# A change to a kernel

A Trainium2 kernel in raw Bass. Each change is traced through the code before it is run; then its result is given, and at the end why.

## The inputs

From the reference program:

~~~python
D_MODEL = 1024
BATCH = 1
SEQ = 256
DEPTH = 2
ATTN_WIDTH = D_MODEL // 2
HEAD_DIM = 64
N_ATTN_HEADS = ATTN_WIDTH // HEAD_DIM
DILATED_PATTERNS = ((128, 1), (512, 4), (2048, 16))
REL_BUCKETS = 32
REL_MAX_DISTANCE = 1024
SSM_WIDTH = D_MODEL - ATTN_WIDTH
SSM_GROUP = 16
SSM_GROUPS = SSM_WIDTH // SSM_GROUP
SSM_STATE = 64
STEP_MIN = 1e-3
STEP_MAX = 1e-1
PEER_HEADS = 8
PEER_KEYS = 128
PEER_EXPERTS = PEER_KEYS * PEER_KEYS
PEER_QUERY_DIM = 128
PEER_TOPK = 16
PEER_CHUNK = 128
EPS = 1e-6
NEG_INF = -1e30
kernel_name = "hybrid_dilated_attn_s5_peer_encoder"
_drawn_inputs = setup_inputs
def setup_inputs(seed: int = 0) -> dict:
    key = jax.random.key(seed)
    ks = jax.random.split(key, 24)
    f32 = jnp.float32
    def nrm(k, shape, scale):
        return jax.random.normal(k, shape, f32) * scale
    mix_in = 3 * ATTN_WIDTH + SSM_WIDTH
    ssm_shape = (DEPTH, 2, SSM_GROUPS, SSM_STATE)
    return {
        "x": nrm(ks[0], (BATCH, SEQ, D_MODEL), 1.0),
        "w_in": nrm(ks[1], (DEPTH, D_MODEL, mix_in), D_MODEL ** -0.5),
        "w_out": nrm(ks[2], (DEPTH, D_MODEL, D_MODEL), D_MODEL ** -0.5),
        "rel_bias": nrm(ks[3], (REL_BUCKETS, N_ATTN_HEADS), 0.5),
        "g_attn": 1.0 + nrm(ks[4], (DEPTH, ATTN_WIDTH), 0.05),
        "g_ssm": 1.0 + nrm(ks[5], (DEPTH, SSM_WIDTH), 0.05),
        "norm_mix": 1.0 + nrm(ks[6], (DEPTH, D_MODEL), 0.05),
        "norm_ffn": 1.0 + nrm(ks[7], (DEPTH, D_MODEL), 0.05),
        "lam_re": -0.5 + nrm(ks[8], ssm_shape, 0.01),
        "lam_im": math.pi * jnp.arange(SSM_STATE, dtype=f32) + nrm(ks[9], ssm_shape, 0.01),
        "log_step": jax.random.uniform(ks[10], (DEPTH, 2, SSM_GROUPS), f32,
                                       minval=math.log(STEP_MIN), maxval=math.log(STEP_MAX)),
        "b_re": nrm(ks[11], (DEPTH, 2, SSM_GROUPS, SSM_STATE, SSM_GROUP), (2 * SSM_GROUP) ** -0.5),
        "b_im": nrm(ks[12], (DEPTH, 2, SSM_GROUPS, SSM_STATE, SSM_GROUP), (2 * SSM_GROUP) ** -0.5),
        "c_re": nrm(ks[13], (DEPTH, 2, SSM_GROUPS, SSM_GROUP, SSM_STATE), (2 * SSM_STATE) ** -0.5),
        "c_im": nrm(ks[14], (DEPTH, 2, SSM_GROUPS, SSM_GROUP, SSM_STATE), (2 * SSM_STATE) ** -0.5),
        "d_skip": nrm(ks[15], (DEPTH, SSM_WIDTH), 1.0),
        "w_glu": nrm(ks[16], (DEPTH, SSM_WIDTH, 2 * SSM_WIDTH), SSM_WIDTH ** -0.5),
        "w_query": nrm(ks[17], (DEPTH, D_MODEL, PEER_HEADS * PEER_QUERY_DIM), D_MODEL ** -0.5),
        "sub_keys": nrm(ks[18], (DEPTH, 2, PEER_HEADS, PEER_KEYS, PEER_QUERY_DIM // 2),
                         (PEER_QUERY_DIM // 2) ** -0.5),
        "expert_u": nrm(ks[19], (DEPTH, PEER_EXPERTS, D_MODEL), D_MODEL ** -0.5),
        "expert_v": nrm(ks[20], (DEPTH, PEER_EXPERTS, D_MODEL), PEER_HEADS ** -0.5),
        "norm_final": 1.0 + nrm(ks[21], (D_MODEL,), 0.05),
    }
def setup_inputs(seed=0):
    import zlib
    import numpy as np
    out = dict(_drawn_inputs(seed))
    spreads = {}
    factors = {}
    for name, (base, spread) in spreads.items():
        noise = np.random.default_rng([zlib.crc32(name.encode()), seed]).standard_normal(out[name].shape)
        drawn = base * np.exp(spread * noise) if base else spread * noise
        out[name] = __import__('jax').numpy.asarray(drawn.astype(out[name].dtype))
    for name, factor in factors.items():
        out[name] = (out[name] * factor).astype(out[name].dtype)
    return out
~~~

## The kernel

This version passes the check below. Parts that the changes do not touch are left out, as marked.

~~~python
import concourse.bass as bass
from concourse import mybir
from contextlib import ExitStack
F32 = mybir.dt.float32
F32R = mybir.dt.float32r
U32 = mybir.dt.uint32
ALU = mybir.AluOpType
ACT = mybir.ActivationFunctionType
AX = mybir.AxisListType
P = 128
D = 1024
S = 256
DEPTH = 2
AW = 512
HD = 64
NH = 8
NQ = 4
# ... lines 18 to 23 stand in the diff
EPS = 1e-6
ROUND = 12582912.0
# ... lines 26 to 48 left out
def encoder(nc, x, w_in, w_out, w_glu, w_query, keys, expert_u, expert_v, rel_bias, gains,
            norm_final, ssm_par, ssm_b, ssm_c, consts, bucket_rows, out):
    ctx = ExitStack()
    with ctx:
        def sb(name, shape, dt=F32):
            return ctx.enter_context(nc.sbuf_tensor(name, shape, dt))
# ... lines 55 to 61 left out
        g_mix, g_ffn, g_cat, d_skip = gain[:, 0:8], gain[:, 8:16], gain[:, 16:24], gain[:, 24:28]
# ... lines 63 to 69 left out
        w_hl = [sb(f"w_hl{i}", [P, 2, S], F32R) for i in range(2)]
        u_raw = [sb(f"u_raw{i}", [P, DC, P]) for i in range(2)]
        v_raw_all = sb("v_raw", [P, 2 * D])
# ... lines 73 to 78 stand in the diff
                for rows in (w_hl[0][:, :, :], w_hl[1][:, :, :], act_w[:, :, :])]
        early_hl = [u_hl[0][:, :, :, :], u_hl[1][:, :, :, :]] + [
            v_hl[i][:, :, :].rearrange("p r (k n) -> p r k n", k=DC) for i in range(2)]
        iota_ps_cols = slice(S, S + PK)
        early_raw = [u_raw[i][:, :, :].rearrange("p k n -> p (k n)") for i in range(2)] + v_raw
        arena = sb("arena", [P, PK * S])
        gates = arena[:, :].rearrange("p (c t) -> p c t", t=S)
        at = [0]
        def take(words):
            at[0] += words
            assert at[0] <= PK * S
            return arena[:, at[0] - words:at[0]]
# ... lines 91 to 100 left out
        attn = take(TT * AW).rearrange("p (a n) -> p a n", a=TT)
        bias_f = take(NH * 3 * P)
        FIRST_READ = -(-at[0] // S)
        bias = bias_f.rearrange("p (h n) -> p h n", h=NH)
        big = at[0]
        tab = take(2 * NT * S).rearrange("p (s n t) -> p s n t", s=2, n=NT)
        turn_f = take(2 * 2 * S)
        turn = turn_f.rearrange("p (s r t) -> p s r t", s=2, r=2)
# ... lines 109 to 122 stand in the diff
        angle_t = probs_f.rearrange("p (n j) -> p n j", j=32)
        pT = take(2 * S).rearrange("p (s a t) -> p s a t", s=2, a=TT)
        yT = take(4 * S).rearrange("p (k t) -> p k t", k=4)
        ysum = take(2 * S).rearrange("p (s t) -> p s t", s=2)
        angle = take(NQ * NT * 32).rearrange("p (n j) -> p n j", j=32)
        par = take(3 * 32).rearrange("p (k n) -> p k n", k=3)
        sm = take(24 * 32).rearrange("p (k n) -> p k n", k=24)
        stat = take(32)
# ... lines 131 to 159 left out
        xb = xs
        gfin = arena[:, TT * D:TT * D + D]
# ... lines 162 to 167 stand in the diff
        s_const = sem("s_const")
        s_memset = sem("s_memset")
# ... lines 170 to 177 left out
        s_bias = sem("s_bias")
        s_layer = sem("s_layer")
# ... lines 180 to 185 left out
        s_p2 = sem("s_p2")
# ... lines 187 to 192 left out
        s_b_ld = [sem(f"s_b_ld{i}") for i in range(2)]
        s_c_ld = sem("s_c_ld")
        s_c_tmp = sem("s_c_tmp")
        s_proj = sem("s_proj")
        s_u_sb = sem("s_u_sb")
        s_qk_sb = sem("s_qk_sb")
        s_v_sb = sem("s_v_sb")
        s_turns = sem("s_turns")
        s_tab = sem("s_tab")
        s_c = sem("s_c")
        s_bu = sem("s_bu")
        s_pp = sem("s_pp")
        s_drive = sem("s_drive")
        s_state = sem("s_state")
        s_outs = sem("s_outs")
        s_outc = sem("s_outc")
        s_y = sem("s_y")
        s_ysum = sem("s_ysum")
        s_yT = sem("s_yT")
        s_score = sem("s_score")
        s_max = sem("s_max")
        s_exp = sem("s_exp")
        s_ptr = sem("s_ptr")
        s_pT = sem("s_pT")
        s_pv = sem("s_pv")
        s_attn = sem("s_attn")
# ... lines 219 to 248 left out
        s_u_ld = [sem(f"s_u_ld{i}") for i in range(2)]
        s_v_ld = [sem(f"s_v_ld{i}") for i in range(2)]
        s_vu_ld = [sem(f"s_vu_ld{i}") for i in range(2)]
        s_uv_ld = [sem(f"s_uv_ld{i}") for i in range(2)]
        s_u_hi = sem("s_u_hi")
        s_v_hi = sem("s_v_hi")
        s_u_lo = sem("s_u_lo")
        s_v_lo = sem("s_v_lo")
        s_u_mm = sem("s_u_mm")
        s_v_mm = sem("s_v_mm")
        s_gelu = sem("s_gelu")
# ... lines 260 to 265 left out
        def col(ap, i, n=1):
            return ap[:, bass.ds(i, n)]
        def over(ap, n):
            return ap.unsqueeze(1).broadcast_to([ap.shape[0], n, ap.shape[1]])
        @block.sync
        def _(sp):
# ... lines 272 to 278 left out
            def load_u(l, c, s):
                sp.dma_start(u_raw[s][:, :, :], expert_u[bass.ds(l * PK + c, 1), :, :]
                             .rearrange("o p n -> (o p) n").rearrange("p (k n) -> p k n", k=DC)).then_inc(s_u_ld[s], 16)
# ... lines 282 to 310 left out
            def layer(l, more):
# ... lines 312 to 314 left out
                with sp.Fori(0, NQ - 1) as q:
# ... lines 316 to 321 left out
                    sp.sem_inc(s_w_free, 1)
                    load_w(it + 1, 0, 2, s_w_qk)
                    sp.wait_ge(s_c_tmp, 1 + it + 1)
# ... lines 325 to 327 left out
                load_b(l * NQ + NQ - 1, 0)
                load_b(l * NQ + NQ - 1, 1)
# ... lines 330 to 344 stand in the diff
                    ih = l * PH + h
                    sp.dma_start(wq_slot[:, s, :, :], w_query[bass.ds(ih, 1), :, :]
                                 .rearrange("o p n -> (o p) n").rearrange("p (k n) -> p k n", k=DC))\
# ... lines 348 to 350 left out
                def next_u(c, s):
                    sp.wait_ge(s_u_lo, l * PK + c - 1)
# ... lines 353 to 402 left out
                with sp.Fori(0, (PK - EARLY - AHEAD - 10) // 2) as i:
                    for s in range(2):
                        next_v(i * 2 + s + EARLY + 10, s)
# ... lines 406 to 419 stand in the diff
            sp.wait_ge(s_layer, 1 + DEPTH)
            sp.dma_start(gfin, norm_final.partition_broadcast(P)).then_inc(s_gfin, 16)
# ... lines 422 to 425 left out
        def _(pe):
# ... lines 427 to 431 left out
            def transposes(src, a, sem_done):
# ... lines 433 to 437 left out
            with pe.Fori(0, DEPTH) as l:
# ... lines 439 to 442 left out
                def project(q, kind, lo, hi):
                    it = l * NQ + q
                    if lo == 0 and kind == 3:
                        pe.wait_ge(s_w_u, 16 * (it + 1))
                        pe.wait_ge(s_v_sb, 1 + it)
                    if lo == 0 and kind == 0:
                        pe.wait_ge(s_w_qk, 16 * (it + 1))
                        pe.wait_ge(s_qk_sb, 1 + it)
                    if lo == 0 and kind == 2:
                        pe.wait_ge(s_w_v, 16 * (it + 1))
                        pe.wait_ge(s_u_sb, it + 1)
                    if kind == 2:
                        for a in range(lo, hi):
                            for k in range(DC):
                                m = pe.matmul(ps[:, 1, a * P:(a + 1) * P], hT[:, k, a * P:(a + 1) * P],
                                              w_slot[:, 2, k, :], start=(k == 0), stop=(k == DC - 1))
                    else:
                        bank, o = {3: (1, S), 0: (0, 0), 1: (0, S)}[kind]
                        for k in range(lo, hi):
                            m = pe.matmul(ps[:, bank, o:o + S], w_slot[:, kind, k, :], hT[:, k, :],
# ... lines 463 to 500 stand in the diff
                                      kT[head * HD:(head + 1) * HD, :], start=False, stop=True)
                    m.then_inc(s_score, 1)
                def prob_transposes(q, head):
                    it = l * NQ + q
                    pe.wait_ge(s_exp, it * 2 + head + 1)
                    pe.wait_ge(s_pT, 1 + it * 2 + head)
# ... lines 507 to 513 stand in the diff
                    it = l * NQ + q
                    pe.wait_ge(s_v_sb, 1 + it + 1)
                    pe.wait_ge(s_pT, 1 + it * 2 + head + 1)
                    for a in range(TT):
                        s = 2 * head + a
                        for b in range(TT):
                            m = pe.matmul(ps[:, 2, s * HD:(s + 1) * HD], pT[:, a, b, :],
                                          v_sb[:, b, head * HD:(head + 1) * HD],
# ... lines 522 to 554 stand in the diff
                for a in range(TT):
                    for half in range(2):
# ... lines 557 to 582 left out
                def up(c, hl, bank, o):
                    n = l * PK + c
                    pe.wait_ge(s_u_lo, n + 1)
                    terms = ((0, 0), (0, 1), (1, 0))
# ... lines 587 to 681 left out
        def _(act):
            AHEAD_BANK = (6, 6, 7, 7, 4, 4, 5, 5)
            AHEAD_HALF = (0, 1, 0, 1, 0, 1, 0, 1)
            def fenced(func=ACT.Copy):
                act.activation(fence[0:1, 0:1], fence[0:1, 1:2], func)
# ... lines 687 to 696 left out
            with act.Fori(0, DEPTH) as l:
                table_of(ACT.Sqrt)
                act.wait_ge(s_layer, 1 + l)
                for a in range(TT):
# ... lines 701 to 703 left out
                    act.activation(stat[:, 2 + a:3 + a], stat[:, a:a + 1], ACT.Sqrt, bias=eps_c,
                                   scale=1.0 / D).then_inc(s_rms, 1)
                act.wait_ge(s_par, 16 * (l + 1))
                act.activation(sm[:, 0, :], par[:, 2, :], ACT.Exp).then_inc(s_p1, 1)
                act.wait_ge(s_p2, l + 1)
                act.activation(sm[:, 3, :], sm[:, 2, :], ACT.Exp)
                act.activation(sm[:, 9, :], sm[:, 7, :], ACT.Sin, scale=TWO_PI_BELOW)
                act.activation(sm[:, 8, :], sm[:, 7, :], ACT.Abs)
# ... lines 712 to 720 stand in the diff
                    act.activation(tab[:, 1, tiles, :], tab[:, 1, tiles, :], ACT.Sin, scale=-TWO_PI_BELOW,
                                   bias=half_pi_c).then_inc(s_tab, 1)
                def copy_u(q):
                    act.drain()
# ... lines 725 to 731 stand in the diff
                    act.activation(qT, ps[:, 0, 0:S], ACT.Copy, scale=HD ** -0.5)
                    act.activation(kT, ps[:, 0, S:2 * S], ACT.Copy).then_inc(s_qk_sb, 1)
                def copy_v(q):
                    act.wait_ge(s_proj, 3 + 3 * (l * NQ + q) + 3)
                    act.wait_ge(s_pv, 1 + l * NQ + q)
                    act.activation(v_sb, ps[:, 1, 0:S].rearrange("p (a n) -> p a n", a=TT), ACT.Copy)\
                        .then_inc(s_v_sb, 1)
# ... lines 739 to 784 stand in the diff
                for a in range(TT):
# ... lines 786 to 792 left out
                    act.activation(stat[:, 20 + 2 * a:22 + 2 * a], stat[:, 16 + 2 * a:18 + 2 * a], ACT.Sqrt,
                                   bias=eps_c, scale=1.0 / AW).then_inc(s_rms, 1)
                def high_u(c, s, nth):
                    act.wait_ge(s_u_ld[s], 16 * (l * U_LD + nth + 1))
                    act.wait_ge(s_u_mm, 2 + l * PK + c - 1)
                    act.activation(u_hl[s][:, 0, :, :], u_raw[s][:, :, :], ACT.Copy).then_inc(s_u_hi, 1)
# ... lines 799 to 894 left out
                def late(i, j, ups):
# ... lines 896 to 909 left out
            act.wait_ge(s_layer, 1 + DEPTH)
# ... lines 911 to 915 left out
            act.activation(stat[:, 2:4], stat[:, 0:2], ACT.Sqrt, bias=eps_c, scale=1.0 / D).then_inc(s_rms, 1)
        @block.vector
        def _(dve):
            dve.memset(rel_sb, 1.0).then_inc(s_relones, 1)
            dve.memset(fence[:, :], 0.0)
            dve.memset(eps_c, EPS)
# ... lines 922 to 933 stand in the diff
                return dve.tensor_tensor(o, a, b, op)
            with dve.Fori(0, DEPTH) as l:
# ... lines 936 to 941 left out
                def gained(dst, a, g, transposed, count, done):
                    for j in range(2):
                        dve.wait_ge(transposed, count + 2 * a + j + 1)
                        tt(dst[:, 4 * j:4 * j + 4, a * P:(a + 1) * P],
                           ps[:, 2 * a + j, :].rearrange("p (c t) -> p c t", c=4),
                           g[:, 4 * j:4 * j + 4].unsqueeze(2).broadcast_to([P, 4, P]), ALU.mult).then_inc(done, 1)
# ... lines 948 to 953 left out
                theta, sig, mag, turns, whole, phi = (sm[:, i, :] for i in (1, 2, 3, 4, 5, 7))
# ... lines 955 to 975 left out
                n_all = NQ * NT
# ... lines 977 to 983 left out
                tt(angle, angle, angle_t, ALU.subtract)
                dve.drain()
# ... lines 986 to 1000 stand in the diff
                    dve.drain()
                    tt(tab[:, 0, tiles, :], tab[:, 0, tiles, :], tab[:, 1, tiles, :], ALU.subtract)\
                        .then_inc(s_turns, 1)
                def two(j, n):
# ... lines 1005 to 1012 stand in the diff
                    tt(turn[:, s, :, :], src, two(1, n), ALU.mult)
                    tt(turn2[:, s, :, :], src, two(0, n), ALU.mult).then_inc(s_pp, 1)
# ... lines 1015 to 1066 stand in the diff
                tt(re, mag, cos, ALU.mult)
                tt(im, mag, sin, ALU.mult)
# ... lines 1069 to 1087 left out
                dve.tensor_scalar(nf_re, f_re, -1.0, None, ALU.mult)
                dve.drain()
# ... lines 1090 to 1099 stand in the diff
                    dve.wait_ge(s_rms, 6 * l + 2 + a + 1)
                    r = 20 + 2 * a
                    dve.reciprocal(stat[:, r:r + 2], stat[:, r:r + 2])
# ... lines 1103 to 1106 left out
                def add_x(a, half):
                    dve.wait_ge(s_wo, 4 * l + 2 * a + half + 1)
# ... lines 1109 to 1266 left out
        def _(pool):
            def tt(o, a, b, op):
                return pool.tensor_tensor(o, a, b, op)
            def low_early(l, c, k):
                pool.wait_ge(s_u_hi, l * PK + c + 1)
                tt(early_hl[k][:, 1, :, :], early_raw[k].rearrange("p (k n) -> p k n", k=DC),
                   early_hl[k][:, 0, :, :].bitcast(F32), ALU.subtract).then_inc(s_u_lo, 1)
            def low_ahead(l, j):
                pool.wait_ge(s_u_hi, l * PK + EARLY + j + 1)
                tt(early_hl[j % 4][:, 1, :, :], u_raw[j % 2][:, :, :],
                   early_hl[j % 4][:, 0, :, :].bitcast(F32), ALU.subtract).then_inc(s_u_lo, 1)
            with pool.Fori(0, DEPTH) as l:
# ... lines 1279 to 1285 stand in the diff
                    pool.wait_ge(s_c_ld, 16 * (it + 1))
                    pool.wait_ge(s_c, 1 + it)
                    tt(fence[:, 3:4], fence[:, 4:5], fence[:, 4:5], ALU.add)
                    tt(c_tmp[:, 0, :, :], cre, f(17), ALU.mult)
                    tt(c_tmp[:, 1, :, :], cim, f(18), ALU.mult)
                    tt(c_tmp[:, 2, :, :], cre, f(20), ALU.mult)
                    tt(c_tmp[:, 3, :, :], cim, f(19), ALU.mult)
                    pool.drain()
                    tt(c_tmp[:, 0, :, :], c_tmp[:, 0, :, :], c_tmp[:, 1, :, :], ALU.subtract)
                    tt(c_tmp[:, 2, :, :], c_tmp[:, 2, :, :], c_tmp[:, 3, :, :], ALU.add).then_inc(s_c_tmp, 1)
                def drives(q, n):
                    s, it = n % 2, l * NQ + q
                    pool.wait_ge(s_pp, 2 + it * NT + n + 1)
                    pool.wait_ge(s_state, 2 * (it * NT + n) + 2)
                    tt(drive[:, s, 0, :], turn[:, s, 0, :], turn2[:, s, 1, :], ALU.add)
                    tt(drive[:, s, 1, :], turn[:, s, 1, :], turn2[:, s, 0, :], ALU.subtract).then_inc(s_drive, 1)
                def turn_out(q, n):
# ... lines 1303 to 1324 stand in the diff
                for j in range(4):
                    low_ahead(l, j)
                pool.wait_ge(s_selT, l + 1)
                low_after = {2: 4, 6: 5, 14: 6, 24: 7}
                for t in range(N_BATCH):
                    pool.wait_ge(s_hot1, l * N_BATCH + t + 1)
                    tt(hot1[t % BATCHES], hot1[t % BATCHES], sel_T[:, 2, t * HOT:(t + 1) * HOT].unsqueeze(2)
                       .broadcast_to([P, HOT, PK]), ALU.mult).then_inc(s_gated, 1)
                    if t in low_after:
                        low_ahead(l, low_after[t])
def kernel(x, w_in, w_out, rel_bias, g_attn, g_ssm, norm_mix, norm_ffn, lam_re, lam_im, log_step,
# ... lines 1336 to 1340 left out
    L = DEPTH
# ... lines 1342 to 1351 left out
    a_v = lay(expert_v, (L, PK, PK, D), (0, 1, 2, 3), (L * PK, PK, D))
    a_gain = np.ascontiguousarray(np.concatenate(
# ... lines 1354 to 1371 stand in the diff
    a_const[:, 0:P] = np.eye(P)
    a_const[:, P:2 * P] = np.eye(P)[::-1]
# ... lines 1374 to 1399 left out
~~~

## The check

Each version is built for the chip and then run in the instruction-level simulator with its race detector on. The run must end, and the outputs must be finite and agree with the reference within bounds. A version can fail by a data race, a semaphore race, a deadlock, NaN or inf, wrong values, a read of memory that it has not written, or a refusal by the build. The simulator fills memory that was never written with NaN and refuses most reads of bytes that still belong to an earlier tile.

## Change 1, to the kernel above

~~~diff
--- before.py
+++ after.py
@@ -18,6 +18,7 @@
 DC = D // P
 TT = S // P
 NT = 8
+PAIRS = NT // 2
 PH = 8
 PK = 128
 TOPK = 16
@@ -73,6 +74,7 @@
         v_raw = [v_raw_all[:, i * D:(i + 1) * D] for i in range(2)]
         u_all = v_raw_all[:, :].rearrange("p (q r t) -> p q r t", q=NQ, r=2)
         act_w = sb("act_w", [P, 2, S])
+        c_more = sb("c_more", [P, 3, NT, 32])
         hot1 = [v_raw[b // 2][:, b % 2 * HOT * PK:(b % 2 + 1) * HOT * PK].rearrange("p (j n) -> p j n", j=HOT)
                 for b in range(BATCHES)]
         hot2 = [rows.rearrange("p r t -> p (r t)").rearrange("p (j n) -> p j n", j=HOT)
@@ -109,14 +111,18 @@
         turn2 = take(2 * 2 * S).rearrange("p (s r t) -> p s r t", s=2, r=2)
         drive = take(2 * 2 * S).rearrange("p (s r t) -> p s r t", s=2, r=2)
         state = take(2 * 2 * S).rearrange("p (s r t) -> p s r t", s=2, r=2)
-        outc = take(2 * 2 * S).rearrange("p (s r t) -> p s r t", s=2, r=2)
-        outs = take(2 * 2 * S).rearrange("p (s r t) -> p s r t", s=2, r=2)
+        outc_a = take(2 * 2 * S).rearrange("p (s r t) -> p s r t", s=2, r=2)
+        outs_a = take(2 * 2 * S).rearrange("p (s r t) -> p s r t", s=2, r=2)
+        outc_b, outs_b = (u_raw[i][:, :, :].rearrange("p k n -> p (k n)").rearrange("p (s r t) -> p s r t", s=2, r=2)
+                          for i in range(2))
+        outc = [outc_a[:, 0, :, :], outc_a[:, 1, :, :], outc_b[:, 0, :, :], outc_b[:, 1, :, :]]
+        outs = [outs_a[:, 0, :, :], outs_a[:, 1, :, :], outs_b[:, 0, :, :], outs_b[:, 1, :, :]]
         w_out_sb = arena[:, big:big + DC * D].rearrange("p (k n) -> p k n", k=DC)
         xn = arena[:, big + DC * D:big + DC * D + TT * D].rearrange("p (a n) -> p a n", a=TT)
         b_f = take(NT * 2 * P)
         b_sb = b_f.rearrange("p (n r m) -> p n r m", n=NT, r=2)
         mixT = b_f.rearrange("p (k t) -> p k t", k=DC)
-        c_sb = take(3 * NT * 32).rearrange("p (j n m) -> p j n m", j=3, n=NT)
+        c_sb0 = take(3 * NT * 32).rearrange("p (j n m) -> p j n m", j=3, n=NT)
         probs_f = take(4 * S)
         probs = probs_f.rearrange("p (s t) -> p s t", s=4)
         c_tmp = take(4 * NT * 32).rearrange("p (j n m) -> p j n m", j=4, n=NT)
@@ -162,6 +168,9 @@
         rows_sb = sel_T[0:33, 0:2, :].rearrange("p k t -> p (k t)")
         rel_sb = sel_T[0:33, 2, 0:NH]
         toep_sb = act_w[0:NH, :, :].rearrange("p k t -> p (k t)")
+        c_sb = [c_sb0, c_more[:, :, :, :]]
+        SCORE_BANK = (2, 4)
+        MAG_BANK = 3
         ps = ctx.enter_context(nc.psum_tensor("ps", [P, 8, 512], F32))
         toep_d = nc.dram_tensor("toep_scratch", [NH, TOEP], F32, kind="Internal")
         x_d = nc.dram_tensor("x_scratch", [P, TT * D], F32, kind="Internal")
@@ -330,15 +339,15 @@
                 sp.wait_ge(s_proj, 3 + (l + 1) * 3 * NQ)
                 sp.dma_start(w_glu_sb, w_glu[bass.ds(l, 1), :, :].rearrange("o p n -> (o p) n")
                              .rearrange("p (k n) -> p k n", k=4)).then_inc(s_wglu, 16)
-                sp.wait_ge(s_y, 2 + (l + 1) * NT * NQ)
+                sp.wait_ge(s_y, 4 + (l + 1) * NT * NQ)
                 sp.dma_start(w_out_sb, w_out[bass.ds(l, 1), :, :].rearrange("o p n -> (o p) n")
                              .rearrange("p (k n) -> p k n", k=DC)).then_inc(s_wout, 16)
                 def first_u(k):
                     sp.dma_start(early_raw[k], expert_u[bass.ds(l * PK + k, 1), :, :]
-                                 .rearrange("o p n -> (o p) n")).then_inc(s_uv_ld[k - 2], 16)
+                                 .rearrange("o p n -> (o p) n")).then_inc(s_u_ld[k] if k < 2 else s_uv_ld[k - 2], 16)
                 sp.wait_ge(s_ysum, 1 + NQ * (l + 1))
-                first_u(2)
-                first_u(3)
+                for k in range(4):
+                    first_u(k)
                 sp.wait_ge(s_x1, TT * (l + 1))
                 sp.dma_start(x_d.ap(), xs_f).then_inc(s_spill, 16)
                 def load_head(h, s):
@@ -406,14 +415,8 @@
                         next_u(i * 2 + s + EARLY + AHEAD + 10, s)
                 for c in range(PK - AHEAD, PK):
                     next_v(c, c % 2)
-                if more:
-                    for s in range(2):
-                        sp.wait_ge(s_u_lo, (l + 1) * PK)
-                        load_u(l + 1, s, s)
             for part in range(4):
                 first_load(0, part)
-            for s in range(2):
-                load_u(0, s, s)
             with sp.Fori(0, DEPTH - 1) as l:
                 layer(l, True)
             layer(DEPTH - 1, False)
@@ -463,38 +466,41 @@
                                           start=(k == 0), stop=(k == DC - 1))
                     if hi == (TT if kind == 2 else DC) and kind != 0:
                         m.then_inc(s_proj, 1)
-                def b_product(q, n):
+                def b_pair(q, p):
+                    it, half = l * NQ + q, p // 2
+                    if p % 2 == 0:
+                        pe.wait_ge(s_b_ld[half], 16 * (it + 1))
+                    if p == 0:
+                        pe.wait_ge(s_u_sb, it + 1)
+                    pe.wait_ge(s_pp, it * NT + 2 * p + 2)
+                    for r in range(2):
+                        for n in (2 * p, 2 * p + 1):
+                            rows = slice(32 * (n % 4), 32 * (n % 4) + 32)
+                            m = pe.matmul(ps[:, 5 + n % 2, r * S:(r + 1) * S], b_sb[rows, n, r, :],
+                                          u_all[rows, q, n // 4, :], start=True, stop=True)
+                            if r:
+                                m.then_inc(s_bu, 1)
+                def c_pair(q, p):
                     it = l * NQ + q
-                    if n % 4 == 0:
-                        pe.wait_ge(s_b_ld[n // 4 % 2], 16 * (it + n // NT + 1))
-                    if n % NT == 0:
-                        pe.wait_ge(s_u_sb, it + n // NT + 1)
-                    pe.wait_ge(s_pp, it * NT + n + 1)
-                    for r in range(2):
-                        m = pe.matmul(ps[:, 5 + n % 2, r * S:(r + 1) * S], b_sb[:, n % NT, r, :],
-                                      u_all[:, bass.ds(q + n // NT, 1), n % 2, :].rearrange("p o t -> p (o t)"),
-                                      start=True, stop=True)
-                    m.then_inc(s_bu, 1)
-                def c_product(q, n):
-                    it = l * NQ + q
-                    if n % NT == 0:
-                        pe.wait_ge(s_ysum, 1 + it + n // NT)
-                        pe.wait_ge(s_c, 1 + it + n // NT + 1)
-                    pe.wait_ge(s_outc, 1 + it * NT + n + 1)
-                    pe.wait_ge(s_outs, it * NT + n + 1)
-                    k, o = n % NT // 2, (n % 2) * S
-                    terms = ((0, outc[:, n % 2, 0, :]), (1, outs[:, n % 2, 1, :]),
-                             (2, outs[:, n % 2, 0, :]), (2, outc[:, n % 2, 1, :]))
-                    for j, (kind, rhs) in enumerate(terms):
-                        m = pe.matmul(ps[32 * k:32 * k + 32, 7, o:o + S], c_sb[:, kind, n % NT, :], rhs,
-                                      start=(j == 0), stop=(j == 3))
-                    m.then_inc(s_y, 1)
+                    if p == 0:
+                        pe.wait_ge(s_ysum, 1 + it)
+                        pe.wait_ge(s_c, 1 + it + 1)
+                    pe.wait_ge(s_outc, 2 + it * NT + 2 * p + 2)
+                    pe.wait_ge(s_outs, 2 + it * NT + 2 * p + 2)
+                    for j, (kind, part) in enumerate(((0, 0), (1, 1), (2, 0), (2, 1))):
+                        for n in (2 * p, 2 * p + 1):
+                            k, o = n % 4, n // 4 * S
+                            src = (outc, outs, outs, outc)[j][n % 4]
+                            m = pe.matmul(ps[32 * k:32 * k + 32, 7, o:o + S], c_sb[q % 2][:, kind, n, :],
+                                          src[:, part, :], start=(j == 0), stop=(j == 3))
+                            if j == 3:
+                                m.then_inc(s_y, 1)
                 def scores(q, head):
                     it = l * NQ + q
                     pe.wait_ge(s_qk_sb, 1 + it + 1)
                     pe.wait_ge(s_attn, 1 + it)
                     for a in range(TT):
-                        dst = ps[:, 2 + head, a * S:(a + 1) * S]
+                        dst = ps[:, SCORE_BANK[head], a * S:(a + 1) * S]
                         pe.matmul(dst, antiident, bias[:, bass.ds(q * 2 + head, 1), P - a * P:P - a * P + S]
                                   .rearrange("p o n -> p (o n)"), start=True, stop=False)
                         m = pe.matmul(dst, qT[head * HD:(head + 1) * HD, a * P:(a + 1) * P],
@@ -507,7 +513,7 @@
                     for a in range(TT):
                         for b in range(TT):
                             o = a * S + b * P
-                            m = pe.transpose(ps[:, 4, o:o + P], probs[:, 2 * head + a, b * P:(b + 1) * P],
+                            m = pe.transpose(ps[:, SCORE_BANK[head], o:o + P], probs[:, 2 * head + a, b * P:(b + 1) * P],
                                              ident)
                     m.then_inc(s_ptr, 1)
                 def values(q, head):
@@ -522,33 +528,47 @@
                                           start=(b == 0), stop=(b == TT - 1))
                     if head:
                         m.then_inc(s_pv, 1)
-                def mix_block(q, more):
-                    for n in range(1, NT + 1 if more else NT):
-                        if n + 2 < NT or more:
-                            b_product(q, n + 2)
-                        if n in (1, 2):
-                            scores(q, n - 1)
-                        if more:
-                            for kind, lo, hi in {1: ((3, 0, 6),), 2: ((3, 6, 8), (0, 0, 2)), 3: ((0, 2, 6),),
-                                                 4: ((0, 6, 8), (1, 0, 2)), 5: ((1, 2, 5),),
-                                                 6: ((1, 5, 8),), 7: ((2, 0, 1),), 8: ((2, 1, 2),)}[n]:
-                                project(q + 1, kind, lo, hi)
-                        c_product(q, n)
-                        if n in (5, 6):
-                            values(q, n - 5)
-                        if n in (4, 5):
-                            prob_transposes(q, n - 4)
+                def attention(q, s, late):
+                    if (s, late) == (0, True):
+                        if q == 0:
+                            pe.wait_ge(s_bias, 16 * (l + 1))
+                        scores(q, 0)
+                    if (s, late) == (1, False):
+                        scores(q, 1)
+                    if (s, late) == (2, False):
+                        prob_transposes(q, 0)
+                    if (s, late) == (2, True):
+                        values(q, 0)
+                    if (s, late) == (3, False):
+                        prob_transposes(q, 1)
+                    if (s, late) == (3, True):
+                        values(q, 1)
+                def projections(q, s, late):
+                    for kind, lo, hi in {(0, False): ((3, 0, 4),), (0, True): ((3, 4, 8),), (1, False): ((0, 0, 3),),
+                                         (1, True): ((0, 3, 8),), (2, False): ((1, 0, 3),), (2, True): ((1, 3, 8),),
+                                         (3, False): ((2, 0, 1),), (3, True): ((2, 1, 2),)}[s, late]:
+                        project(q, kind, lo, hi)
                 pe.wait_ge(s_hT, (2 * l + 1) * 4)
-                for kind in (3, 0, 1, 2):
-                    project(0, kind, 0, TT if kind == 2 else DC)
-                b_product(0, 0)
-                b_product(0, 1)
-                b_product(0, 2)
-                c_product(0, 0)
-                with pe.Fori(0, NQ - 1) as q:
-                    pe.wait_ge(s_bias, 16 * (l + 1))
-                    mix_block(q, True)
-                mix_block(NQ - 1, False)
+                project(0, 3, 0, DC)
+                project(0, 0, 0, DC)
+                b_pair(0, 0)
+                project(0, 1, 0, DC)
+                project(0, 2, 0, TT)
+                b_pair(0, 1)
+                for g in range(NQ * PAIRS):
+                    q, s = divmod(g, PAIRS)
+                    if s:
+                        attention(q, s, False)
+                    if q + 1 < NQ:
+                        projections(q + 1, s, False)
+                    if g + 2 < NQ * PAIRS:
+                        b_pair((g + 2) // PAIRS, (g + 2) % PAIRS)
+                    if g:
+                        c_pair((g - 1) // PAIRS, (g - 1) % PAIRS)
+                    if q + 1 < NQ:
+                        projections(q + 1, s, True)
+                    attention(q, s, True)
+                c_pair(NQ - 1, PAIRS - 1)
                 pe.wait_ge(s_wglu, 16 * (l + 1))
                 pe.wait_ge(s_yT, 1 + NQ * (l + 1))
                 pe.wait_ge(s_attn, 1 + NQ * (l + 1))
@@ -712,9 +732,9 @@
                 act.drain()
                 act.activation(sm[:, 10, :], sm[:, 8, :], ACT.Sin, scale=-TWO_PI_BELOW, bias=half_pi_c)\
                     .then_inc(s_p3, 1)
-                def angles(q, half):
-                    tiles = slice(half * NT // 2, (half + 1) * NT // 2)
-                    act.wait_ge(s_turns, 2 * (l * NQ + q) + half + 1)
+                def angles(g):
+                    tiles = slice(g % PAIRS * 2, g % PAIRS * 2 + 2)
+                    act.wait_ge(s_turns, l * NQ * PAIRS + g + 1)
                     act.activation(tab[:, 1, tiles, :], tab[:, 0, tiles, :], ACT.Abs)
                     act.drain()
                     act.activation(tab[:, 0, tiles, :], tab[:, 0, tiles, :], ACT.Sin, scale=TWO_PI_BELOW)
@@ -725,7 +745,7 @@
                     act.wait_ge(s_proj, 3 + 3 * (l * NQ + q) + 1)
                     fenced()
                     for r, src in enumerate((ps[:, 1, S:2 * S], ps[:, 1, S:2 * S][:, ::-1])):
-                        m = act.activation(u_all[:, bass.ds(q, 1), r, :].rearrange("p o t -> p (o t)"), src, ACT.Copy)
+                        m = act.activation(u_all[:, q, r, :], src, ACT.Copy)
                     m.then_inc(s_u_sb, 1)
                 def copy_qk(q):
                     act.wait_ge(s_proj, 3 + 3 * (l * NQ + q) + 2)
@@ -739,46 +759,55 @@
                 def copy_c(q):
                     it = l * NQ + q
                     act.wait_ge(s_c_tmp, 1 + it + 1)
-                    act.wait_ge(s_y, 2 + it * NT)
-                    act.activation(c_sb[:, 0, :, :], c_tmp[:, 0, :, :], ACT.Copy)
-                    act.activation(c_sb[:, 1, :, :], c_tmp[:, 0, :, :], ACT.Copy, scale=-1.0)
-                    act.activation(c_sb[:, 2, :, :], c_tmp[:, 2, :, :], ACT.Copy).then_inc(s_c, 1)
-                def mix_block(q, more):
-                    it = l * NQ + q
-                    angles(q, 1)
+                    if q >= 2:
+                        act.wait_ge(s_y, 4 + (it - 1) * NT)
+                    act.activation(c_sb[q % 2][:, 0, :, :], c_tmp[:, 0, :, :], ACT.Copy)
+                    act.activation(c_sb[q % 2][:, 1, :, :], c_tmp[:, 0, :, :], ACT.Copy, scale=-1.0)
+                    act.activation(c_sb[q % 2][:, 2, :, :], c_tmp[:, 2, :, :], ACT.Copy).then_inc(s_c, 1)
+                def exps(q, head):
+                    act.wait_ge(s_max, (l * NQ + q) * 2 + head + 1)
+                    for a in range(TT):
+                        s = 2 * head + a
+                        m = act.activation(probs[:, s, :], ps[:, SCORE_BANK[head], a * S:(a + 1) * S], ACT.Exp,
+                                           bias=stat[:, 8 + s:9 + s], accum_out=stat[:, 12 + s:13 + s])
+                    m.then_inc(s_exp, 1)
+                def copy_probs(q, head):
+                    act.wait_ge(s_ptr, 1 + (l * NQ + q) * 2 + head + 1)
+                    act.activation(pT, ps[:, SCORE_BANK[head], :].rearrange("p (s a n) -> p s a n", s=2, a=TT), ACT.Copy)\
+                        .then_inc(s_pT, 1)
+                def gelu_y(q):
+                    act.drain()
+                    act.wait_ge(s_ysum, 1 + l * NQ + q + 1)
+                    fenced(ACT.Gelu)
+                    act.activation(yT[:, q, :], ysum[:, 1, :], ACT.Gelu).then_inc(s_yT, 1)
+                copy_u(0)
+                copy_qk(0)
+                angles(0)
+                angles(1)
+                copy_v(0)
+                angles(2)
+                copy_c(0)
+                for q in range(NQ):
+                    more = q + 1 < NQ
+                    angles(q * PAIRS + 3)
+                    if q:
+                        gelu_y(q - 1)
                     if more:
                         copy_u(q + 1)
-                    for head in range(2):
-                        act.wait_ge(s_max, it * 2 + head + 1)
-                        for a in range(TT):
-                            s = 2 * head + a
-                            m = act.activation(probs[:, s, :], ps[:, 2 + head, a * S:(a + 1) * S], ACT.Exp,
-                                               bias=stat[:, 8 + s:9 + s], accum_out=stat[:, 12 + s:13 + s])
-                        m.then_inc(s_exp, 1)
-                    for head in range(2):
-                        if head and more:
-                            angles(q + 1, 0)
-                        act.wait_ge(s_ptr, 1 + it * 2 + head + 1)
-                        act.activation(pT, ps[:, 4, :].rearrange("p (s a n) -> p s a n", s=2, a=TT), ACT.Copy)\
-                            .then_inc(s_pT, 1)
+                    exps(q, 0)
+                    exps(q, 1)
                     if more:
+                        angles(q * PAIRS + 4)
+                    copy_probs(q, 0)
+                    if more:
+                        angles(q * PAIRS + 5)
                         copy_qk(q + 1)
+                    copy_probs(q, 1)
+                    if more:
                         copy_c(q + 1)
-                    act.drain()
-                    act.wait_ge(s_ysum, 1 + it + 1)
-                    fenced(ACT.Gelu)
-                    act.activation(yT[:, bass.ds(q, 1), :].rearrange("p o n -> p (o n)"), ysum[:, 1, :],
-                                   ACT.Gelu).then_inc(s_yT, 1)
-                    if more:
+                        angles(q * PAIRS + 6)
                         copy_v(q + 1)
-                copy_u(0)
-                copy_qk(0)
-                angles(0, 0)
-                copy_c(0)
-                copy_v(0)
-                with act.Fori(0, NQ - 1) as q:
-                    mix_block(q, True)
-                mix_block(NQ - 1, False)
+                gelu_y(NQ - 1)
                 act.wait_ge(s_attn, 1 + NQ * (l + 1))
                 for a in range(TT):
                     squares(attn[:, a, :], AW, 16 + 2 * a, probs_f[:, a * AW:(a + 1) * AW])
@@ -922,12 +951,13 @@
             dve.memset(half_pi_c, HALF_PI).then_inc(s_memset, 1)
             dve.sem_inc(s_hot_free, 4)
             dve.sem_inc(s_gates, 4)
-            for counter in (s_u_mm, s_v_mm, s_gelu, s_pp, s_drive, s_y):
+            for counter in (s_u_mm, s_v_mm, s_gelu, s_pp, s_drive, s_outc, s_outs):
                 dve.sem_inc(counter, 2)
             dve.sem_inc(s_proj, 3)
             dve.sem_inc(s_state, 4)
+            dve.sem_inc(s_y, 4)
             dve.sem_inc(s_bu, NT)
-            for counter in (s_layer, s_c, s_c_tmp, s_qk_sb, s_v_sb, s_attn, s_pT, s_pv, s_outc, s_ysum, s_yT,
+            for counter in (s_layer, s_c, s_c_tmp, s_qk_sb, s_v_sb, s_attn, s_pT, s_pv, s_ysum, s_yT,
                             s_ptr, s_sc, s_sc_sb, s_sc_used):
                 dve.sem_inc(counter, 1)
             def tt(o, a, b, op):
@@ -986,15 +1016,18 @@
                 tt(angle_t, wide(12), ab, ALU.mult)
                 dve.drain()
                 tt(angle, angle, angle_t, ALU.add)
-                def block_turns(q, half, first=False):
-                    it = l * NQ + q
-                    tiles = slice(half * NT // 2, (half + 1) * NT // 2)
-                    some = angle[:, bass.ds(q * NT + half * NT // 2, NT // 2), :]
-                    shape = [P, NT // 2, 16, 16]
+                def block_turns(g):
+                    q, p = divmod(g, PAIRS)
+                    tiles = slice(2 * p, 2 * p + 2)
+                    some = angle[:, q * NT + 2 * p:q * NT + 2 * p + 2, :]
+                    shape = [P, 2, 16, 16]
                     a_part = some[:, :, 0:16].unsqueeze(3).broadcast_to(shape)
                     b_part = some[:, :, 16:32].unsqueeze(2).broadcast_to(shape)
                     dve.drain()
-                    dve.wait_ge(s_outc, 1 + it * NT - (0 if half or first else NT // 2))
+                    if q:
+                        done = 2 + l * NQ * NT + 2 * (g - PAIRS + 1)
+                        dve.wait_ge(s_outc, done)
+                        dve.wait_ge(s_outs, done)
                     tt(tab[:, 0, tiles, :].rearrange("p n (a b) -> p n a b", a=16), a_part, b_part, ALU.add)
                     dve.drain()
                     dve.tensor_scalar(tab[:, 1, tiles, :], tab[:, 0, tiles, :], ROUND, ROUND, ALU.add, ALU.subtract)
@@ -1005,8 +1038,8 @@
                     return over(tab[:, j, n % NT, :], 2)
                 def turn_in(q, n):
                     s, it = n % 2, l * NQ + q
-                    if n % 4 == 0:
-                        dve.wait_ge(s_tab, 2 * it + n // 4 + 1)
+                    if s == 0:
+                        dve.wait_ge(s_tab, it * PAIRS + n // 2 + 1)
                     dve.wait_ge(s_bu, NT + it * NT + n + 1)
                     dve.wait_ge(s_drive, it * NT + n + 1)
                     src = ps[:, 5 + s, :].rearrange("p (r t) -> p r t", r=2)
@@ -1015,52 +1048,40 @@
                 def scan(q, n):
                     s, it = n % 2, l * NQ + q
                     dve.wait_ge(s_drive, 2 + it * NT + n + 1)
-                    dve.wait_ge(s_y, it * NT + n + 1)
-                    r_all = col(mag, q * NT + n).broadcast_to([P, S])
+                    dve.wait_ge(s_outc, it * NT + n + 1)
+                    dve.wait_ge(s_outs, it * NT + n + 1)
+                    r_all = ps[:, MAG_BANK, q * NT + n:q * NT + n + 1].broadcast_to([P, S])
                     for r in range(2):
                         dve.tensor_tensor_scan(state[:, s, r, :], r_all, drive[:, s, r, :], 0.0,
                                                ALU.mult, ALU.add).then_inc(s_state, 1)
-                    dve.wait_ge(s_state, 4 + 2 * (it * NT + n + 1))
-                    tt(outs[:, s, :, :], state[:, s, :, :], two(0, n), ALU.mult).then_inc(s_outs, 1)
                 def row_max(q, head):
                     dve.wait_ge(s_score, (l * NQ + q) * 2 + head + 1)
                     dve.tensor_reduce(stat[:, 8 + 2 * head:10 + 2 * head],
-                                      ps[:, 2 + head, :].rearrange("p (a n) -> p a n", a=TT), AX.X, ALU.max,
+                                      ps[:, SCORE_BANK[head], :].rearrange("p (a n) -> p a n", a=TT), AX.X, ALU.max,
                                       negate=True).then_inc(s_max, 1)
                 def attn_out(q):
                     dve.wait_ge(s_pv, 1 + l * NQ + q + 1)
                     dve.reciprocal(stat[:, 24:28], stat[:, 12:16])
                     dve.drain()
                     for s in range(4):
-                        m = dve.tensor_scalar(attn[:, s % 2, bass.ds((q * 2 + s // 2) * HD, HD)],
+                        m = dve.tensor_scalar(attn[:, s % 2, (q * 2 + s // 2) * HD:(q * 2 + s // 2 + 1) * HD],
                                               ps[:, 2, s * HD:(s + 1) * HD], stat[:, 24 + s:25 + s], None,
                                               ALU.mult)
                     m.then_inc(s_attn, 1)
-                def mix_block(q, more):
+                def y_sum(q):
                     it = l * NQ + q
-                    for n in range(1, NT + 1 if more else NT):
-                        if n + 1 < NT or more:
-                            turn_in(q, n + 1)
-                        if n == 1:
-                            block_turns(q, 1)
-                        if n in (2, 3):
-                            row_max(q, n - 2)
-                        scan(q, n)
-                        if n == 4 and more:
-                            block_turns(q + 1, 0)
-                        if n == 7:
-                            attn_out(q)
-                    dve.wait_ge(s_y, 2 + (it + 1) * NT)
-                    dve.scalar_tensor_tensor(ysum[:, 0, :],
-                                             u_all[:, bass.ds(q, 1), 0, :].rearrange("p o t -> p (o t)"),
-                                             col(d_skip, q), ps[:, 7, 0:S], ALU.mult, ALU.add)
+                    dve.wait_ge(s_y, 4 + (it + 1) * NT)
+                    dve.scalar_tensor_tensor(ysum[:, 0, :], u_all[:, q, 0, :], d_skip[:, q:q + 1], ps[:, 7, 0:S],
+                                             ALU.mult, ALU.add)
                     dve.drain()
                     dve.wait_ge(s_yT, 1 + it)
                     tt(ysum[:, 1, :], ysum[:, 0, :], ps[:, 7, S:2 * S][:, ::-1], ALU.add).then_inc(s_ysum, 1)
                 dve.wait_ge(s_tr, 8 * l + 4)
                 dve.memset(fence[:, 2:3], 0.0)
-                block_turns(0, 0, first=True)
+                for g in range(3):
+                    block_turns(g)
                 dve.wait_ge(s_p3, l + 1)
+                dve.tensor_copy(ps[:, MAG_BANK, 0:n_all], mag)
                 sin, cos = sm[:, 9, :], sm[:, 10, :]
                 re, im, den, tmp = (sm[:, i, :] for i in (13, 14, 15, 16))
                 f_re, f_im, nf_re, nf_im = (sm[:, i, :] for i in (17, 18, 19, 20))
@@ -1090,10 +1111,25 @@
                 dve.tensor_scalar(nf_im, f_im, -1.0, None, ALU.mult).then_inc(s_coef, 1)
                 turn_in(0, 0)
                 turn_in(0, 1)
-                scan(0, 0)
-                with dve.Fori(0, NQ - 1) as q:
-                    mix_block(q, True)
-                mix_block(NQ - 1, False)
+                for g in range(NQ * PAIRS):
+                    q, s = divmod(g, PAIRS)
+                    if g + 1 < NQ * PAIRS:
+                        for j in range(2):
+                            turn_in((g + 1) // PAIRS, (g + 1) % PAIRS * 2 + j)
+                    if q and s == 0:
+                        attn_out(q - 1)
+                    scan(q, 2 * s)
+                    if s == 1:
+                        row_max(q, 0)
+                    scan(q, 2 * s + 1)
+                    if q and s == 0:
+                        y_sum(q - 1)
+                    if s == 1:
+                        row_max(q, 1)
+                    if g + 3 < NQ * PAIRS:
+                        block_turns(g + 3)
+                attn_out(NQ - 1)
+                y_sum(NQ - 1)
                 def gated_mix(a):
                     dve.wait_ge(s_sig, l * TT + a + 1)
                     tt(ssm[:, a, :], ps[:, 2 * a, :], ssm[:, a, :], ALU.mult).then_inc(s_ssm, 1)
@@ -1279,7 +1315,7 @@
                 def c_terms(q):
                     it = l * NQ + q
                     def f(i):
-                        return sm[:, i, bass.ds(q * NT, NT)].unsqueeze(2).broadcast_to([P, NT, 32])
+                        return sm[:, i, q * NT:(q + 1) * NT].unsqueeze(2).broadcast_to([P, NT, 32])
                     cre, cim = c_raw[:, :, 0, :], c_raw[:, :, 1, :]
                     pool.drain()
                     pool.wait_ge(s_coef, l + 1)
@@ -1303,22 +1339,19 @@
                     it = l * NQ + q
                     pool.wait_ge(s_state, 4 + 2 * (it * NT + n + 1))
                     pool.wait_ge(s_y, it * NT + n + 1)
-                    tt(outc[:, n % 2, :, :], state[:, n % 2, :, :], over(tab[:, 1, n % NT, :], 2), ALU.mult)\
-                        .then_inc(s_outc, 1)
-                def mix_block(q, more):
-                    for n in range(1, NT + 1 if more else NT):
-                        if n + 1 < NT or more:
-                            drives(q, n + 1)
-                        turn_out(q, n)
-                        if n == 5 and more:
-                            c_terms(q + 1)
-                c_terms(0)
+                    for dst, j, done in ((outc, 1, s_outc), (outs, 0, s_outs)):
+                        tt(dst[n % 4], state[:, n % 2, :, :], over(tab[:, j, n, :], 2), ALU.mult).then_inc(done, 1)
                 drives(0, 0)
                 drives(0, 1)
-                turn_out(0, 0)
-                with pool.Fori(0, NQ - 1) as q:
-                    mix_block(q, True)
-                mix_block(NQ - 1, False)
+                c_terms(0)
+                for g in range(NQ * PAIRS):
+                    q, s = divmod(g, PAIRS)
+                    for j in range(2):
+                        if g + 1 < NQ * PAIRS:
+                            drives((g + 1) // PAIRS, (g + 1) % PAIRS * 2 + j)
+                        turn_out(q, 2 * s + j)
+                    if s == 1 and q + 1 < NQ:
+                        c_terms(q + 1)
                 with pool.Fori(0, EARLY_LD) as i:
                     for k in range(4):
                         low_early(l, i * 4 + k, k)
@@ -1354,18 +1387,18 @@
         [columns(norm_mix, 8), columns(norm_ffn, 8), columns(g_attn, 4), columns(g_ssm, 4),
          columns(d_skip, 4)], axis=2))
     def per_state(a):
-        return np.asarray(a).reshape(L, 2, NQ, 4, 2, 64).transpose(0, 4, 5, 2, 3, 1).reshape(L, P, 32)
+        return np.asarray(a).reshape(L, 2, NQ, 4, 2, 64).transpose(0, 4, 5, 2, 1, 3).reshape(L, P, 32)
     steps = np.broadcast_to(np.asarray(log_step)[..., None], (L, 2, 32, 64))
     a_par = np.ascontiguousarray(np.stack([per_state(lam_re), per_state(lam_im), per_state(steps)], axis=2))
-    a_b = np.zeros((L, NQ, 4, 2, 16, 4, 2, 2, 2, 64), f32)
-    a_c = np.zeros((L, NQ, 2, 64, 4, 2, 2, 2, 16), f32)
+    a_b = np.zeros((L, NQ, 4, 2, 16, 2, 4, 2, 2, 64), f32)
+    a_c = np.zeros((L, NQ, 2, 64, 2, 4, 2, 2, 16), f32)
     for r, (b, c) in enumerate(((b_re, c_re), (b_im, c_im))):
         b = np.asarray(b).reshape(L, 2, NQ, 4, 2, 64, 16)
         c = np.asarray(c).reshape(L, 2, NQ, 4, 2, 16, 64)
         for k in range(4):
             for g in range(2):
-                a_b[:, :, k, g, :, k, :, r, g, :] = b[:, :, :, k, g].transpose(0, 2, 4, 1, 3)
-                a_c[:, :, g, :, k, :, r, g, :] = c[:, :, :, k, g].transpose(0, 2, 4, 1, 3)
+                a_b[:, :, k, g, :, :, k, r, g, :] = b[:, :, :, k, g].transpose(0, 2, 4, 1, 3)
+                a_c[:, :, g, :, :, k, r, g, :] = c[:, :, :, k, g].transpose(0, 2, 4, 1, 3)
     a_b = a_b.reshape(L * NQ, P, NT * 2 * P)
     a_c = a_c.reshape(L * NQ, P, NT * 2 * 32)
     a_const = np.zeros((P, NCONST), f32)
~~~

### Trace

1. The diff in order.
 - Adds `PAIRS = 4` and `c_more`, 3·8·32·4 = 3072 bytes per partition.
 - `outc`/`outs` become four slots each; two of the four lie in `u_raw[0]`/`u_raw[1]`. `c_sb` becomes two buffers. `SCORE_BANK = (2, 4)`, `MAG_BANK = 3`.
 - SP: `s_y` offset 4; `first_u` loads k = 0..3; the early `load_u` calls go.
 - PE: `b_pair`, `c_pair`, scores and transposes in bank 2 or 4, unrolled loop.
 - ACT: `angles(g)`, `copy_c` into `c_sb[q % 2]`, new order.
 - DVE: initial counts; `block_turns(g)`; `mag` copied to PSUM; `outs` product removed.
 - Pool: `turn_out` makes both products.
 - Host: tile order becomes n = direction·4 + k.

2. Host layout. `transpose(0, 4, 5, 2, 1, 3)` gives (L, g, state, q, direction, k), so n = 4·dir + k. The slice `a_b[:, :, k, g, :, :, k, r, g, :]` has shape (L, NQ, 16, 2, 64), and the transposed `b` matches it. The `a_c` slice is (L, NQ, 64, 2, 16), also matching. In `b_pair`, rows `32 * (n % 4)` are block k, and `u_all[rows, q, n // 4, :]` picks forward or reversed u. Dropped rows of `b_sb` are the zeros of `a_b`. In `c_pair`, k = n%4 and o = n//4·S, which is what `y_sum` reads. The four terms keep their (kind, source, part) pairing. Values agree.

3. Are the 32-row operands legal? Starts are 0/32/64/96; the Trainium skill's TensorE page allows those row positions. Two row tiles of one tiling mode must not write one bank and quadrant together: in pair 0, rows 0 write bank 5 and rows 32 write bank 6. Pair 1 reuses bank 5 from rows 64 only after `s_pp` ≥ it·8+4. With initial 2, that means both tiles of pair 0 have been read. Closed.

4. Interleaved accumulation in bank 7. Pair 0 opens k = 0 and 1 at once, with `start` on each. The Trainium skill's PSUM page puts the zero region at bank × quadrant, and the two outputs fill separate quadrants. Pair 2 starts in quadrant 0 at column S after pair 0's group has ended; bits are cleared there, data stays. Fine.

5. Slots of `outc`/`outs`. For global tile T, `turn_out` waits `s_y` ≥ T+1 with initial 4, so T−3 products are done, ending with tile T−4. That frees slot n%4. `c_pair` waits both counters at 2+2p+2 (plus it·8), initial 2: the whole pair is written. `scan` T waits both at T+1: tile T−2 is out, freeing `state`. `drives` waits `s_state` ≥ 2T+2 with initial 4: tile T−2 scanned. Counts match.

6. `tab` reuse. `block_turns(4)` waits `s_outc` and `s_outs` ≥ 2+2·1 = 4: pair 0 is finished by Pool, and its `turn_in` is earlier on DVE. For g = 15: 2+24, pairs 0..11. `angles` waits g+1 and `turn_in` waits pair+1; layer 1 adds 16 to each. For q = 0 no wait is needed within the layer, since each tile's slot is first used there; the earlier layer precedes through `s_layer`.

7. The reused `u_raw`. Pool writes `outc_b` at tile 2, before PE reads it. The old early expert loads would have overlapped this; both sites are removed. `first_u(0)` now follows `s_ysum` ≥ 1+4(l+1), after the last `y_sum`, which waited for every `s_y`. So all reads of both buffers end before the DMA. Each slot still gets one first load on `s_u_ld[k]`, keeping `nth` counts. In layer 1, Pool's writes hang on `s_pp`, behind the layer's start. Could `high_early(0, 0, 0, False)` block ACT? It is after `gelu_y(3)`, and the load needs only DVE's `y_sum(3)`. No.

8. `c_sb`. For q = 2, `copy_c` waits 4+8(it−1): products of q−2 finished. For q < 2 the previous layer is over. `c_pair` waits `s_c` ≥ it+2, so the buffer is written. `c_terms(q+1)` waits `copy_c(q)`, freeing `c_tmp`.

9. Bank 2: scores head 0 → `row_max` → `exps` → transposes (wait `s_exp`) → `copy_probs` → `values` (wait `s_pT`) → `attn_out`; the next scores wait `s_attn`. Bank 4: scores head 1, transposes, copy; the next write waits the same `s_attn`, which follows `s_pT`. `pT` is rewritten only after `s_ptr` of a transpose issued behind the previous `values`; the skill states matmuls complete in program order. Closed.

10. Bank 3. `tensor_copy(ps[:, MAG_BANK, 0:n_all], mag)` writes columns 0..31 after `s_p3`. The `gained` reads of bank 3 are earlier on DVE. Later drains and `turn_in` sit before the first scan. A scan has one PSUM and one SBUF input, allowed for VectorE. PE's next printed use of low banks is behind `s_yT`, after all scans.

11. Deadlock, by hand. Start: project 3, 0, `b_pair(0,0)` needs from ACT only `copy_u(0)`; ACT reaches that first. `copy_qk(0)` needs project 1, next on PE. `b_pair(0,1)` needs `turn_in` 0 and 1, whose tables are `angles(0)`. Trip g = 0: `project(1, 3)` needs `copy_v(0)`, issued after `angles(1)`, whose turns precede the loop. Middle, q = 1: DVE g = 4 runs `turn_in` of pair 5 (`angles(5)`, issued in ACT's q = 0), then `attn_out(0)` and `y_sum(0)`; the latter needs `c_pair` 3, which PE issues at g = 4 after `b_pair` 6, needing `turn_in` of pair 5, already done. `angles(7)` needs the end of DVE g = 4. `exps(1, 1)` needs `row_max` at g = 5. `angles(8)` then serves DVE g = 7. PE g = 6 transposes need `exps(1,0)`, ahead of `angles(8)`. Last: g = 15 then `c_pair(3,3)`, `attn_out(3)`, `y_sum(3)`, `gelu_y(3)`. `y_sum(3)` needs `gelu_y(2)`, at the start of ACT's q = 3. No cycle.

12. SP's `load_b` waits are left out. Tile counts on `s_bu` keep their meaning, and the printed lines show no new cycle. Only 3 KiB of SBUF is added; the total cannot be formed.

13. Forecast: no fault found. The riskiest access is Pool's write of `outc_b`/`outs_b` in `u_raw` against the expert DMA; `sp.wait_ge(s_ysum, 1 + NQ * (l + 1))` before all four `first_u` calls closes it. Residual risk: left-out SP waits and space.

Verdict before the run: it passes the check (chance of passing: 77 in 100).

### Result

The version passed the check. It also gave the right result on a Trainium2 chip.

## Why change 1 passed

A near version failed with a data race:

~~~text
RaceCondition: Single-core race (core 0)
READ(arena) without proper synchronization with prior op WRITE(arena) which is Activation instruction #9, but this READ is only synchronized with Activation instructions through #8.
Prior Instruction I-4121 : ACT Activation wait:S[s_p2]>=R[Activation_tmp_4105] out=[dt.float32@arena_set+29888:[[32768, 128], [1, 32]]] in=[dt.float32@arena_set+29856:[[32768, 128], [1, 32]], 0, 1, 0] func=ActivationFunctionType.Exp 
Current Instruction I-5858 : DVE TensorCopy out=[dt.float32@ps_set+1536:[[4096, 128], [1, 32]]] in=[dt.float32@arena_set+29888:[[32768, 128], [1, 32]]] 
~~~

From that version to this one:

~~~diff
--- before.py
+++ after.py
@@ -1079,8 +1079,8 @@
                 dve.wait_ge(s_tr, 8 * l + 4)
                 dve.memset(fence[:, 2:3], 0.0)
-                dve.tensor_copy(ps[:, MAG_BANK, 0:n_all], mag)
                 for g in range(3):
                     block_turns(g)
                 dve.wait_ge(s_p3, l + 1)
+                dve.tensor_copy(ps[:, MAG_BANK, 0:n_all], mag)
                 sin, cos = sm[:, 9, :], sm[:, 10, :]
                 re, im, den, tmp = (sm[:, i, :] for i in (13, 14, 15, 16))
~~~

The change moves each scan's decay factor into PSUM: `dve.tensor_copy(ps[:, MAG_BANK, 0:n_all], mag)`. Its source `mag` is `sm[:, 3, :]`, written by ScalarE in `act.activation(sm[:, 3, :], sm[:, 2, :], ACT.Exp)`, an instruction without an increment of its own. VectorE may read it only after a wait that covers that activation. In this version the copy stands directly after `dve.wait_ge(s_p3, l + 1)`. `s_p3` is raised by the later activation into `sm[:, 10, :]`, behind the `Exp` on the same queue and behind an `act.drain()`, so the wait covers the `Exp`.

The near version had the copy ahead of the three `block_turns` calls and of that wait. Its message names this pair: the ACT `Exp` waiting on `s_p2`, writing arena at +29888, and the DVE `TensorCopy` reading the same bytes into `ps` at +1536 (3·512 words, bank 3), synchronized only through Activation #8 when #9 was needed. The one differing line is the copy's place.

The rule comes from the message and from the Trainium skill's overview, by which engines run in parallel and synchronize only through semaphores. In the printed lines of the kernel before the change `mag` was read only in `scan` and in the coefficient products, all after the `s_p3` wait. This version also ran right on a chip; the near version on a chip is not run.

The trace in hindsight. The forecast was right. Step 10 decided it: it places the copy into bank 3 "after `s_p3`", the order the near version lacked (it had the wait, but behind the copy), though it does not say that the wait covers the `Exp` write of `mag`; step 13 ranks `u_raw` as riskier. Step 7 is incomplete rather than false on the `u_raw` reuse: its layer-1 guard, "behind the layer's start", rests on lines partly left out. Step 12 rests on left-out `load_b` waits and an unformed space total; step 10's "next printed use of low banks" also leans on omitted lines. The pass settles those doubts for the build and simulator, and the chip result shows right values there. Rechecked counts in steps 5, 6 and 8 agree with the code. Step 10's sentence on PE's low banks is too wide as worded: `project` writes banks 0 and 1, and `scores` and `values` write bank 2, during the scans and before the `s_yT` wait. It can hold for bank 3 alone, whose next use by PE is not printed.

To carry over. When a change adds an early VectorE copy of a value that ScalarE produces, check that the copy stands after a wait that covers the producing activation, such as one whose increment is on that activation or a later one on that queue, not merely after a wait on some earlier step.
